# A change to a kernel

A Trainium2 kernel in raw Bass. Each change is traced through the code before it is run; then its result is given, and at the end why.

## The inputs

From the reference program:

~~~python
D_MODEL = 1024
BATCH = 1
SEQ = 512
DEPTH = 2
CHUNK = 64
N_MIXERS = 2
HEAD_SIZE = 64
N_HEADS = D_MODEL // HEAD_SIZE
D_FF = 4 * D_MODEL
CONV_WIDTH = 3
D_DECAY_LORA = 64
D_AAA_LORA = 64
D_MV_LORA = 32
D_GATE_LORA = 160
N_CONV_LAYERS = (DEPTH + 1) // 2
N_RWKV_LAYERS = DEPTH // 2
N_VRES = max(N_RWKV_LAYERS - 1, 0)
N_MOD = 6
NORM_EPS = 1e-6
GN_EPS = 64e-5
N_A_LAYERS = DEPTH // 2
N_B_LAYERS = DEPTH - N_A_LAYERS
GDN_HEADS = 8
GDN_DK = 128
GDN_DV = 128
GDN_KDIM = GDN_HEADS * GDN_DK
GDN_VDIM = GDN_HEADS * GDN_DV
QKV_DIM = 2 * GDN_KDIM + GDN_VDIM
GDN_PROJ_DIM = QKV_DIM + GDN_VDIM + 2 * GDN_HEADS
CONV_WIDTH_2 = 4
SB_HEADS = 8
SB_DH = D_MODEL // SB_HEADS
SB_DIM = SB_HEADS * SB_DH
Q_BLOCK = 128
D_FF_2 = -(-8 * D_MODEL // (3 * 256)) * 256
EPS = 1e-6
_drawn_inputs = setup_inputs
def setup_inputs(seed=0):
    out = dict(first_inputs(seed))
    for name, value in second_inputs(seed + 1).items():
        if name != "x":
            out[name + "_2"] = value
    return out
def setup_inputs(seed=0):
    import zlib
    import numpy as np
    out = dict(_drawn_inputs(seed))
    spreads = {}
    factors = {'rw_w1': 8.0,
     'rw_w2': 8.0,
     'rw_a0': 7.363,
     'rw_a1': 7.137,
     'rw_a2': 7.176,
     'rw_k_k': 2.97,
     'rw_ln_w': 7.011,
     'rw_ln_b': 8.0,
     'attn_norm_2': 5.245,
     'ffn_norm_2': 5.213,
     'gdn_o_gain_2': 8.0,
     'kv_norm_2': 24.507,
     'k_gain_2': 24.186,
     'sb_q_gain_2': 23.656}
    for name, (base, spread) in spreads.items():
        noise = np.random.default_rng([zlib.crc32(name.encode()), seed]).standard_normal(out[name].shape)
        drawn = base * np.exp(spread * noise) if base else spread * noise
        out[name] = __import__('jax').numpy.asarray(drawn.astype(out[name].dtype))
    for name, factor in factors.items():
        out[name] = (out[name] * factor).astype(out[name].dtype)
    return out
~~~

## The kernel

This version passes the check below. Parts that the changes do not touch are left out, as marked.

~~~python
from contextlib import ExitStack
import numpy as np
import concourse.bass as bass
from concourse import mybir
from concourse.alu_op_type import AluOpType as ALU
F32 = mybir.dt.float32
F32R = mybir.dt.float32r
ACT = mybir.ActivationFunctionType
SCRATCH = 4096
P = 128
T = 512
KT = 8
D = 1024
COLS = {}
def _cols():
    at = 0
# ... lines 17 to 91 left out
        self.handle, self.n, self.value, self.final = handle, 0, {}, False
    def up(self, *step):
        self.n += 1
        if not self.final and step in self.value:
            raise ValueError(f"{self.handle.name} {step} counted twice")
        if self.final and self.value.get(step) != self.n:
            raise ValueError(f"{self.handle.name} {step} counted otherwise")
        self.value[step] = self.n
        return self.handle, 1
    def at(self, *step):
        return self.handle, (self.value[step] if self.final else 1)
# ... lines 103 to 106 left out
    def use(self, key, tally, *step, hold=False):
        while self.n % len(self.tiles) in self.held:
            self.n += 1
        i = self.n % len(self.tiles)
        self.n += 1
        if hold:
            self.held.add(i)
        if key in self.turn:
            raise ValueError(f"{key} planned twice")
        self.turn[key] = (i, self.last[i], tally)
        self.last[i] = (tally, step)
    def let_go(self, key):
        self.held.discard(self.turn[key][0])
    def tile(self, key):
        return self.tiles[self.turn[key][0]]
    def free(self, key):
        _, last, tally = self.turn[key]
        return last[0].at(*last[1]) if last else (tally.handle, 0)
class Nothing:
    def then_inc(self, sem, n):
        return self
def nothing(*a, **k):
    return Nothing()
class Dry:
    def __init__(self):
        self.matmul = self.transpose = self.activation = self.table = self.tensor_tensor = nothing
        self.tensor_scalar = self.scalar_tensor_tensor = self.tensor_tensor_scan = self.tensor_copy = nothing
        self.memset = self.dma_start = self.reciprocal = self.tensor_reduce = self.tensor_tensor_reduce = nothing
    def wait_ge(self, sem, value):
        pass
# ... lines 137 to 139 left out
    def wait_ge(self, sem, value):
        if self.reached.get(sem.name, 0) < value:
            self.reached[sem.name] = value
            self.e.wait_ge(sem, value)
# ... lines 144 to 147 left out
class Scalar(Engine):
    def __init__(self, e):
        super().__init__(e)
        self.activation, self.table = e.activation, e.preload_act_table_set
class Vector(Engine):
    def __init__(self, e):
        super().__init__(e)
        self.tensor_tensor, self.tensor_scalar, self.tensor_copy = e.tensor_tensor, e.tensor_scalar, e.tensor_copy
        self.scalar_tensor_tensor, self.tensor_tensor_scan = e.scalar_tensor_tensor, e.tensor_tensor_scan
        self.tensor_tensor_reduce = e.tensor_tensor_reduce
        self.reciprocal, self.tensor_reduce = e.reciprocal, e.tensor_reduce
class Pool(Engine):
    def __init__(self, e):
        super().__init__(e)
        self.tensor_tensor, self.memset = e.tensor_tensor, e.memset
def build(nc, x, cols, crow, tab, w, lo2, out):
    ctx = ExitStack()
    with ctx:
        at = [SCRATCH + 128]
        def place(name, shape, dt, off=None):
            size = 4 * int(np.prod(shape[1:]))
            if off is None:
                off = at[0]
                at[0] += (size + 31) // 32 * 32
            return nc.alloc_sbuf_tensor_at(name, shape, dt, offset=off)
        X = place("X", [P, KT, T], F32)
# ... lines 174 to 189 left out
        RST = place("RST", [P, T], F32)
        ACC = place("ACC", [P, T], F32)
        TMP = place("TMP", [P, 2, T], F32)
        SM = place("SM", [P, 64], F32)
        row_at = at[0]
        CROW = place("CROW", [P, D], F32)
        assert at[0] <= 229368, at[0]
        W0 = place("W0", [P, 16, D], F32, ar_at)
        HX = place("HX", [P, KT, T], F32, hh_at + 16384)
        CSIL = EX[:, 0:KT]
        U = place("U", [P, 2, T + 2], F32, ar_at + 32768 + 16384)
# ... lines 201 to 206 left out
        def eps_col(v):
            a, _ = TAB["eps"]
            return TB[:, a + EPS[v]:a + EPS[v] + 1]
        def tb(name, rows=slice(0, P)):
            a, n = TAB[name]
            return TB[rows, a:a + n]
# ... lines 213 to 215 left out
        PS = [ctx.enter_context(nc.psum_tensor(f"ps{i}", [P, 512], F32)) for i in range(8)]
# ... lines 217 to 227 left out
        mm, norm_mm = tally("dense_summed"), tally("norm_summed")
        scan_mm, gdn_mm, att_mm = tally("scan_summed"), tally("gdn_summed"), tally("att_summed")
        hi, half, out_act = tally("weight_high"), tally("input_high"), tally("out_activated")
        norm_act, square = tally("norm_activated"), tally("squared")
        scan_act, gdn_act, att_act = tally("scan_activated"), tally("gdn_activated"), tally("att_activated")
        lo, ada = tally("weight_low"), tally("modulation_summed")
        norm_vec, out_vec, res = tally("norm_vector"), tally("out_vector"), tally("residual_added")
# ... lines 235 to 278 left out
        big, sml, tmp = Ring(PS[0:4]), Ring(PS[4:8]), Ring([TMP[:, 0, :], TMP[:, 1, :]])
# ... lines 280 to 300 left out
        def vector_low(e, j, part=0, parts=1):
# ... lines 302 to 323 left out
        def vector_scale(e, pos):
# ... lines 325 to 327 left out
            for c, n, tag in ((P, 1, "W"), (P + 64, 4, "A")):
                a = COLS["mu"][0] + 8 * n
                part = tile[:, :, c:c + 64]
                e.tensor_tensor(part, part, CC[:, a:a + 8][:, :, None].broadcast_to((P, KT, 64)),
# ... lines 332 to 339 left out
        def modulation(e, f, tile, before):
# ... lines 341 to 343 left out
            e.tensor_tensor_reduce(out=ADA[:, 2 * d:2 * d + 2, :], in0=tile, in1=CROW[:, :].rearrange("p (a b) -> p a b", a=2),
                                   scale=1.0, scalar=col("ada_b", f), op0=ALU.mult, op1=ALU.add,
# ... lines 346 to 351 left out
        def vector_gain(e, tag, g0, layer, which, s):
# ... lines 353 to 356 left out
            e.scalar_tensor_tensor(out=SM[:, s:s + 8], in0=MOD[:, a:a + 8], scalar=1.0, in1=CC[:, g:g + 8],
# ... lines 358 to 360 left out
                plan_square(tag, k)
        def plan_square(tag, k):
            if k == KT - 1 and tag != "final":
                tmp.use(("square", tag, k), norm_mm, tag)
            else:
                tmp.use(("square", tag, k), sumsq, tag, k)
        def squares_of(tag):
            return ("attn0", "final") if tag == "final" else (tag,)
        def sums_of(tag):
            return EX if tag == "attn0" else ACC
        def scalar_square(e, tag, k):
            for t in squares_of(tag):
                scale = 1.0
                if t == "attn0":
                    scale = SM[:, 56 + k:57 + k]
                    e.wait_ge(*norm_vec.at("both", "root"))
                if k:
                    e.wait_ge(*tmp.free(("square", t, k)))
                e.activation(tmp.tile(("square", t, k)) if k else sums_of(t)[:, :], X[:, k, :], ACT.Square,
                             scale=scale).then_inc(*square.up(t, k))
        def pool_squares(e, tag):
            for k in range(1, KT):
                for t in squares_of(tag):
                    if k == KT - 1 and t != "final":
                        continue
                    e.wait_ge(*square.at(t, k))
                    if k > 1:
                        e.wait_ge(*sumsq.at(t, k - 1))
                    e.tensor_tensor(sums_of(t)[:, :], sums_of(t)[:, :], tmp.tile(("square", t, k)),
                                    ALU.add).then_inc(*sumsq.up(t, k))
        def scalar_both(e):
            g = CC[:, COLS["final_g"][0]:COLS["final_g"][0] + 8]
            e.wait_ge(*norm_vec.at("both", "v"))
            e.activation(SM[:, 48:56], SM[:, 56:64], ACT.Ln).then_inc(*norm_act.up("both", "ln"))
            e.wait_ge(*norm_act.at("both", "ln"))
            e.activation(SM[:, 48:56], SM[:, 48:56], ACT.Exp, scale=-0.5).then_inc(*norm_act.up("both", "exp"))
        def vector_both(e):
            a, b = COLS["final_g"][0], COLS["attn_norm"][0]
            g, v, r, t = CC[:, a:a + 8], SM[:, 56:64], SM[:, 48:56], SM[:, 16:24]
            e.wait_ge(s_cols, 16)
            e.tensor_tensor(v, g, g, ALU.mult).then_inc(*norm_vec.up("both", "g2"))
            e.wait_ge(*norm_vec.at("both", "g2"))
            e.tensor_scalar(v, v, 1e-6, None, ALU.add).then_inc(*norm_vec.up("both", "v"))
            yield
            e.wait_ge(*norm_act.at("both", "exp"))
            e.tensor_tensor(t, r, r, ALU.mult).then_inc(*norm_vec.up("both", "r2"))
            e.wait_ge(*norm_vec.at("both", "r2"))
            e.tensor_tensor(t, t, v, ALU.mult).then_inc(*norm_vec.up("both", "r"))
            e.wait_ge(*norm_vec.at("both", "r"))
            e.tensor_scalar(t, t, -0.5, 1.5, ALU.mult, ALU.add).then_inc(*norm_vec.up("both", "s"))
            e.wait_ge(*norm_vec.at("both", "s"))
            e.tensor_tensor(t, t, r, ALU.mult).then_inc(*norm_vec.up("both", "rstd"))
            e.wait_ge(*norm_vec.at("both", "rstd"))
            e.tensor_tensor(v, v, t, ALU.mult).then_inc(*norm_vec.up("both", "root"))
            e.tensor_tensor(r, g, CC[:, b:b + 8], ALU.mult).then_inc(*norm_vec.up("both", "gain"))
            yield
        def plan_rms(tag):
            sml.use(("rms", tag), norm_vec, tag, "r")
            tmp.use(("rms", tag), norm_vec, tag, "rstd")
        def tensor_rms(e, tag, sums=ACC):
            e.wait_ge(s_tab, 16)
            last = tag == "final"
            e.wait_ge(*sumsq.at(tag, 7 if last else 6))
            e.wait_ge(*sml.free(("rms", tag)))
            o = e.matmul(sml.tile(("rms", tag))[:, :], tb("ones"), sums[:, :], start=True, stop=last)
            if not last:
                e.wait_ge(*square.at(tag, 7))
                o = e.matmul(sml.tile(("rms", tag))[:, :], tb("ones"), tmp.tile(("square", tag, 7)), start=False,
                             stop=True)
            o.then_inc(*norm_mm.up(tag))
        def scalar_rsqrt(e, into, ps, scale, eps, step, *key):
            n = into.shape[0]
            e.activation(into, ps, ACT.Ln, scale=scale, bias=eps_col(eps)[0:n]).then_inc(*step.up(*key, "ln"))
            e.wait_ge(*step.at(*key, "ln"))
            e.activation(into, into, ACT.Exp, scale=-0.5).then_inc(*step.up(*key, "exp"))
        def vector_rsqrt(e, into, also, ps, scale, eps, step, *key):
            e.scalar_tensor_tensor(out=also, in0=ps, scalar=eps / scale, in1=into, op0=ALU.add,
                                   op1=ALU.mult).then_inc(*step.up(*key, "r"))
            e.wait_ge(*step.at(*key, "r"))
            e.scalar_tensor_tensor(out=also, in0=also, scalar=-0.5 * scale, in1=into, op0=ALU.mult,
                                   op1=ALU.mult).then_inc(*step.up(*key, "s"))
            e.wait_ge(*step.at(*key, "s"))
            e.scalar_tensor_tensor(out=into, in0=also, scalar=1.5, in1=into, op0=ALU.add,
                                   op1=ALU.mult).then_inc(*step.up(*key, "rstd"))
        def scalar_rms(e, tag, eps=1e-6):
            e.table("natural_log_exp_and_others")
            e.wait_ge(*norm_mm.at(tag))
            scalar_rsqrt(e, RST[:, :], sml.tile(("rms", tag))[:, :], 1.0 / D, eps, norm_act, tag)
        def vector_rms(e, tag, eps=1e-6):
            e.wait_ge(*norm_act.at(tag, "exp"))
            if tag == "sb":
                e.tensor_scalar(EX[:, :], sml.tile(("rms", tag))[:, :], 1e-6 / D, 1e-12, ALU.mult,
                                ALU.add).then_inc(*norm_vec.up(tag, "eps"))
            e.wait_ge(*tmp.free(("rms", tag)))
            vector_rsqrt(e, RST[:, :], tmp.tile(("rms", tag)), sml.tile(("rms", tag))[:, :], 1.0 / D, eps,
                         norm_vec, tag)
        def plan_split(tag):
            for k in range(KT):
                tmp.use(("split", tag, k), norm_vec, tag, "lo", k)
        def vector_split(e, tag, gcol, bcol, of=None, ks=range(KT)):
            def low(k):
                e.wait_ge(*half.at(tag, k))
# ... lines 463 to 471 left out
            for k in ks:
                e.wait_ge(*tmp.free(("split", tag, k)))
                e.scalar_tensor_tensor(out=tmp.tile(("split", tag, k)), in0=X[:, k, :], scalar=gcol(k),
                                       in1=RST[:, :], op0=ALU.mult,
# ... lines 476 to 481 left out
        def scalar_split(e, tag, bcol, free, of=None, ks=range(KT)):
            if free and not of:
                e.wait_ge(*mm.at(*free))
            for k in ks:
# ... lines 486 to 488 left out
                e.activation(HH[:, k, :], tmp.tile(("split", tag, k)), ACT.Identity,
                             bias=bcol(k) if bcol else 0.0).then_inc(*half.up(tag, k))
        def split_high(tag):
            return lambda k: half.at(tag, k)
        def split_low(tag):
            return lambda k: norm_vec.at(tag, "lo", k)
        def tensor_group(e, tag, n, group, k, H, L, high, low, ring=None):
# ... lines 496 to 505 left out
            for m in group:
                ps, cs = ring.tile((tag, m)), slice(P * (m - first), P * (m - first) + P)
                e.matmul(ps[:, :], wh[:, k, cs], H[:, k, :], start=(k == 0), stop=False)
                e.matmul(ps[:, :], wl[:, k, cs], H[:, k, :], start=False, stop=False)
            if n == 0:
                e.wait_ge(*low(k))
            for m in group:
                ps, cs = ring.tile((tag, m)), slice(P * (m - first), P * (m - first) + P)
                o = e.matmul(ps[:, :], wh[:, k, cs], L[:, k, :], start=False, stop=(k == kt - 1))
# ... lines 515 to 518 left out
        def tensor_dense(e, tag, H, L, high, low, after=None, hooked=True, begun=(0,), norm=None, first=0):
            for n, j in enumerate(J[tag]):
                if n < first:
                    continue
# ... lines 523 to 525 left out
                for group in ([tiles] if n == 0 else [[m] for m in tiles]):
                    for k in range(begun[n] if n < len(begun) else 0, kt):
                        if norm and n == 0 and k == kt - 1:
                            tensor_rms(e, norm)
# ... lines 530 to 533 left out
        def plan_residual(tag, squares):
            for n, j in enumerate(J[tag]):
                plan_take(j)
                per = shape(j)[2] // P
                for m in range(n * per, n * per + per):
                    big.use((tag, m), res, tag, m)
                    for t in squares_of(squares) if squares and m else ():
                        plan_square(t, m)
        def vector_residual(e, tag, gcol, layer, which, then=None):
            for m, ks in residual_turns(tag, then):
                if m % (8 // len(J[tag])) == 0:
                    vector_take(e, ("take", J[tag][m * len(J[tag]) // 8]))
                for k in ks[0]:
                    vector_low_input(e, then, k)
                ps = big.tile((tag, m))
                e.wait_ge(*mm.at(tag, m))
                if gcol:
                    e.wait_ge(*ada.at(48 * layer + 8 * which + m))
                    e.scalar_tensor_tensor(out=X[:, m, :], in0=ps[:, :], scalar=gcol(m), in1=X[:, m, :],
                                           op0=ALU.mult, op1=ALU.add).then_inc(*res.up(tag, m))
                else:
                    e.tensor_tensor(X[:, m, :], X[:, m, :], ps[:, :], ALU.add).then_inc(*res.up(tag, m))
                for k in ks[1]:
                    vector_low_input(e, then, k)
        def vector_low_input(e, tag, k):
            e.wait_ge(*half.at(tag, k))
            e.scalar_tensor_tensor(out=HL[:, k, :], in0=X[:, k, :], scalar=UNSCALED[tag](k),
                                   in1=HH[:, k, :].bitcast(F32), op0=ALU.mult,
                                   op1=ALU.subtract).then_inc(*norm_vec.up(tag, "lo", k))
        UNSCALED = {"ffn0": lambda k: col("ffn_norm", k), "ffn1": lambda k: col("ffn_norm", 8 + k),
# ... lines 564 to 568 left out
                elif tag in ("gout", "so"):
                    yield m, (range(7), (7,)) if m == 7 else ((), ())
                else:
                    yield m, ((), (m,))
        def scalar_residual(e, tag, squares, then=None, before=None):
            for m, ks in residual_turns(tag, then):
                if m % (8 // len(J[tag])) == 0:
                    scalar_take(e, ("take", J[tag][m * len(J[tag]) // 8]))
                for k in ks[0]:
                    scalar_high_input(e, then, k, read(tag, (tag, 7), k))
                if squares or then:
                    e.wait_ge(*res.at(tag, m))
                if squares:
                    scalar_square(e, squares, m)
                for k in ks[1]:
                    scalar_high_input(e, then, k, mm.at(*before) if before else mm.at(tag, 7))
        def scalar_high_input(e, tag, k, free):
            e.wait_ge(*free)
            e.activation(HH[:, k, :], X[:, k, :], ACT.Identity, scale=UNSCALED[tag](k)).then_inc(*half.up(tag, k))
        def plan_conv():
            plan_rms("conv")
            for k in range(3):
                sml.use(("shift", k), norm_act, "shift", k)
            plan_split("conv")
            for n, j in enumerate(J["conv_in"]):
# ... lines 594 to 602 left out
            plan_residual("conv_out", "mlp0")
        def conv_ring(m):
            return sml if m in (4, 5) else big
# ... lines 606 to 609 left out
        def tensor_shift(e, k):
            e.wait_ge(s_ad[k], 32)
            e.wait_ge(*sml.free(("shift", k)))
            for q in range(KT):
                o = e.matmul(sml.tile(("shift", k))[:, 0:1], W0[:, k, P * q:P * q + P], CSIL[:, q:q + 1],
                             start=(q == 0), stop=(q == KT - 1))
            o.then_inc(*norm_mm.up("shift", k))
        def tensor_conv(e):
            e.wait_ge(s_tab, 16)
            e.wait_ge(*sml.free(("rms", "conv")))
            e.wait_ge(*norm_vec.at("conv", "sum", KT - 1))
            e.matmul(sml.tile(("rms", "conv"))[:, :], tb("ones"), ACC[:, :], start=True,
                     stop=True).then_inc(*norm_mm.up("conv"))
            e.wait_ge(*norm_act.at("silu columns"))
# ... lines 624 to 633 left out
            tensor_dense(e, "conv_out", GH, GL, conv_high, conv_low)
        def first_shift(k):
            return norm_act.at("shift", k) if k < 3 else ada.at(k)
        def scalar_conv(e):
            for k in range(KT):
                e.wait_ge(s_x[k // 2], 16)
                e.activation(HX[:, k, :] if k else ACC[:, :], X[:, k, :], ACT.Square).then_inc(*square.up("conv", k))
            e.wait_ge(s_row, 16)
            e.activation(CROW[:, :], CROW[:, :], ACT.Silu).then_inc(*norm_act.up("silu"))
            e.wait_ge(s_cols, 16)
            c0 = COLS["c"][0]
            e.activation(CSIL, CC[:, c0:c0 + KT], ACT.Silu).then_inc(*norm_act.up("silu columns"))
            scalar_rms(e, "conv")
            scalar_high(e, 0)
            for k in range(KT):
                g = col("norm_g", k)
                e.wait_ge(*ada.at(KT + k))
                e.activation(SM[:, 8 + k:9 + k], MOD[:, 8 + k:9 + k], ACT.Identity, scale=g,
                             bias=g).then_inc(*norm_act.up("gain", k))
                if k < 3:
                    e.wait_ge(*norm_mm.at("shift", k))
                    e.activation(MOD[:, k:k + 1], sml.tile(("shift", k))[:, 0:1], ACT.Identity,
                                 bias=col("ada_b", k)).then_inc(*norm_act.up("shift", k))
                e.wait_ge(*first_shift(k))
                e.wait_ge(*norm_vec.at("conv", "t", k))
                e.activation(HH[:, k, :], tmp.tile(("split", "conv", k)), ACT.Identity,
                             bias=modcol(0, 0, k)).then_inc(*half.up("conv", k))
# ... lines 661 to 664 left out
            for n, j in enumerate(J["conv_in"]):
                scalar_take(e, ("take", j))
                for m in (2 * n, 2 * n + 1):
# ... lines 668 to 673 left out
                    elif m % 6 in (4, 5):
                        e.wait_ge(*out_vec.at("y", m))
                        e.wait_ge(*norm_mm.at("shift", 2))
# ... lines 677 to 679 left out
        def vector_first(e, f):
            e.wait_ge(*norm_act.at("silu"))
# ... lines 682 to 684 left out
        def vector_first_low(e, k):
            e.wait_ge(*half.at("conv", k))
# ... lines 687 to 690 left out
        def vector_conv(e):
            for k in range(1, KT):
                e.wait_ge(*square.at("conv", k))
# ... lines 694 to 700 left out
            for k in range(KT):
                e.wait_ge(*tmp.free(("split", "conv", k)))
                e.wait_ge(*norm_act.at("gain", k))
                e.scalar_tensor_tensor(out=tmp.tile(("split", "conv", k)), in0=X[:, k, :], scalar=SM[:, 8 + k:9 + k],
                                       in1=RST[:, :], op0=ALU.mult,
# ... lines 706 to 718 left out
            for n, j in enumerate(J["conv_in"]):
                vector_take(e, ("take", j))
                for m in (2 * n, 2 * n + 1):
# ... lines 722 to 725 left out
                    if m % 6 in (1, 3):
# ... lines 727 to 730 left out
                        e.tensor_tensor(U[:, f, 2:T + 2], ps[:, :], tmp.tile(("gate", m - 1)),
# ... lines 732 to 735 left out
                        e.tensor_scalar(CV[:, f, :], U[:, f, 0:T], col("conv_w", k), None,
                                        ALU.mult).then_inc(*out_vec.up("c0", m))
                        for q in (1, 2):
                            e.wait_ge(*out_vec.at(f"c{q - 1}", m))
                            e.scalar_tensor_tensor(out=CV[:, f, :], in0=U[:, f, q:q + T],
                                                   scalar=col("conv_w", 8 * q + k), in1=CV[:, f, :], op0=ALU.mult,
                                                   op1=ALU.add).then_inc(*out_vec.up(f"c{q}", m))
                    elif m % 6 in (4, 5):
                        e.wait_ge(*out_vec.at("c2", 6 * (m // 6) + 1 + 2 * f))
                        e.tensor_tensor(CV[:, f, :], CV[:, f, :], ps[:, :],
                                        ALU.mult).then_inc(*out_vec.up("y", m))
                        e.wait_ge(*out_act.at("conv_hi", k))
                        e.tensor_tensor(GL[:, k, :], CV[:, f, :], GH[:, k, :].bitcast(F32),
                                        ALU.subtract).then_inc(*out_vec.up("conv_lo", k))
            vector_residual(e, "conv_out", lambda m: modcol(0, 2, m), 0, 2)
        def pool_conv(e):
            e.wait_ge(*ada.at(2 * KT - 1))
            e.memset(U[:, :, 0:2], 0.0).then_inc(*scan_pool.up("pad"))
            pool_squares(e, "mlp0")
        def load_first(e, k):
            for f in (KT + k, k):
                e.dma_start(W0[:, f, :], w["ada"][f // 2, :, D * (f % 2):D * (f % 2) + D]).then_inc(s_ad[k], 16)
        def plan_up(tag):
            for n, j in enumerate(J[tag]):
                plan_take(j)
                for m in (2 * n, 2 * n + 1):
                    big.use((tag, m), out_act, tag, "relu", m)
# ... lines 763 to 767 left out
        def scalar_up(e, tag, before):
            for n, j in enumerate(J[tag]):
                scalar_take(e, ("take", j))
                for m in (2 * n, 2 * n + 1):
# ... lines 772 to 776 left out
                    e.activation(t, t, ACT.Square).then_inc(*out_act.up(tag, "square", m))
                    e.wait_ge(*out_act.at(tag, "square", m))
                    e.wait_ge(*mm.at(*before))
                    e.activation(GH[:, m, :], t, ACT.Identity).then_inc(*out_act.up(tag, "high", m))
        def vector_up(e, tag):
            for n, j in enumerate(J[tag]):
# ... lines 783 to 806 left out
        def vector_mlp(e, a):
            s = 16 + 16 * a
            vector_gain(e, f"mlp{a}", 16 * a + 8, a, 4, s)
            both = vector_both(e) if a else iter(())
# ... lines 811 to 838 left out
        def vector_gate(e, tag, norm):
            for n, j in enumerate(J[tag]):
                vector_take(e, ("take", j))
                if n == 0 and norm:
                    vector_rms(e, norm)
                    e.wait_ge(*norm_vec.at(norm, "rstd"))
# ... lines 845 to 850 left out
                e.tensor_tensor(t, t, RST[:, :], ALU.mult).then_inc(*out_vec.up(tag, "rescaled", n))
# ... lines 852 to 863 left out
        def tensor_swiglu(e, a):
            for g in range(2):
                tensor_dense(e, f"gu{a}{g}", HH, HL, split_high(f"ffn{a}"), split_low(f"ffn{a}"),
                             norm=None if g else f"ffn{a}")
# ... lines 868 to 916 left out
        def tensor_lora(e):
# ... lines 918 to 922 left out
            for k in range(KT):
                e.wait_ge(*half.at("h", k))
# ... lines 925 to 938 left out
            for k in range(KT):
                e.wait_ge(*half.at("mixG", k))
# ... lines 941 to 953 left out
            tensor_rms(e, "rwkv")
# ... lines 955 to 965 left out
        def scalar_projections(e):
            scalar_rms(e, "rwkv")
            scalar_take(e, ("take", J["lora"][0]))
            e.wait_ge(*mm.at("down01", 7))
            for k in range(KT):
                e.wait_ge(*norm_vec.at("ht", k))
                e.activation(HT[:, k, 1:T + 1], tmp.tile(("ht", k)), ACT.Identity,
                             bias=modcol(1, 0, k)).then_inc(*half.up("ht", k))
                e.wait_ge(*half.at("ht", k))
                e.wait_ge(*scan_pool.at("first"))
                e.activation(PH[:, k, :], HT[:, k, :], ACT.Identity).then_inc(*half.up("h", k))
# ... lines 977 to 996 left out
        def vector_mix(e, tag, n):
            def low(k):
                e.wait_ge(*half.at("mix" + tag, k))
# ... lines 1000 to 1012 left out
        def vector_projections(e):
            vector_gain(e, "rwkv", 16, 1, 1, 24)
            vector_rms(e, "rwkv")
            e.wait_ge(*norm_vec.at("rwkv", "rstd"))
            def low(k):
                e.wait_ge(*half.at("h", k))
                e.tensor_tensor(PL[:, k, :], HT[:, k, :], PH[:, k, :].bitcast(F32),
                                ALU.subtract).then_inc(*norm_vec.up("h", "lo", k))
            for k in range(KT):
                e.wait_ge(*tmp.free(("ht", k)))
                e.scalar_tensor_tensor(out=tmp.tile(("ht", k)), in0=X[:, k, :], scalar=SM[:, 24 + k:25 + k],
                                       in1=RST[:, :], op0=ALU.mult, op1=ALU.mult).then_inc(*norm_vec.up("ht", k))
# ... lines 1025 to 1039 left out
        def pool_projections(e):
            e.wait_ge(*mm.at("down01", 7))
            e.memset(HT[:, :, 0:1], 0.0).then_inc(*scan_pool.up("first"))
            e.wait_ge(*scan_pool.at("first"))
            for k in range(KT):
                e.wait_ge(*half.at("ht", k))
# ... lines 1046 to 1057 left out
        for b, (one, two) in enumerate((even, odd)):
# ... lines 1059 to 1237 left out
                o = e.matmul(prep_b.tile(("at", m))[rows(hh), 64 * c:64 * c + 64], RI[b][rows(hh), c, 128:192],
                             tb("idk", rows(hh)), start=True, stop=True)
# ... lines 1240 to 1271 left out
        def scalar_pre(e, m):
# ... lines 1273 to 1283 left out
            e.wait_ge(*scan_vec.at("sums", m))
            e.activation(T0, T6, ACT.Square).then_inc(*scan_act.up("kk2", m))
# ... lines 1286 to 1293 left out
            e.activation(DI, h64(T1), ACT.Exp, scale=-NE).then_inc(*scan_act.up("ep", m))
            e.activation(T3, T1, ACT.Exp, scale=NE).then_inc(*scan_act.up("em", m))
# ... lines 1296 to 1304 left out
            e.activation(RH[b][:, :, 64:128], h64(prep_b.tile(("at", m))[:, :]),
                         ACT.Copy).then_inc(*scan_act.up("at", m))
# ... lines 1307 to 1321 left out
        def vector_pre(e, m):
# ... lines 1323 to 1334 left out
            e.tensor_tensor_scan(T1, RM[:, :], T0, 0.0, ALU.mult, ALU.add).then_inc(*scan_vec.up("sums", m))
# ... lines 1336 to 1369 left out
            e.tensor_reduce(MEAN, v3, mybir.AxisListType.X, ALU.add).then_inc(*scan_vec.up("mean", m))
# ... lines 1371 to 1384 left out
            e.tensor_tensor(TT[b][:, :, :], BG[b][:, :, 128:192], over(tb2("up"), 8),
                            ALU.mult).then_inc(*scan_vec.up("t00", m))
# ... lines 1387 to 1395 left out
        def pool_pre(e, m):
# ... lines 1397 to 1418 left out
            for g in range(2):
                e.wait_ge(*scan_vec.at("gb", m, g))
                e.tensor_tensor(BG[b][:, 4 * g:4 * g + 4, 64:192], BG[b][:, 4 * g:4 * g + 4, 64:192],
                                over(tb("rwm"), 4), ALU.mult).then_inc(*scan_pool.up("masked", m, g))
# ... lines 1423 to 1428 left out
            e.tensor_tensor(TT[b][:, :, :], TT[b][:, :, :], over(tb("idk"), 8), ALU.add).then_inc(*scan_pool.up("t0", m))
# ... lines 1430 to 1554 left out
        def scalar_post(e, m):
# ... lines 1556 to 1564 left out
            e.activation(F1, PY[:, :], ACT.Square).then_inc(*scan_act.up("y2", m))
# ... lines 1566 to 1575 left out
        def vector_post(e, m):
# ... lines 1577 to 1601 left out
            e.tensor_reduce(SSQ, h64(F1), mybir.AxisListType.X, ALU.add).then_inc(*scan_vec.up("ssq", m))
            yield
            yield
            e.wait_ge(*scan_act.at("tail", m, "exp"))
# ... lines 1606 to 1624 left out
        def tensor_wo(e, n):
            if n < 2:
                return
            e.wait_ge(*lo.at(J["wo"][0]))
            for k in range(3):
                tensor_group(e, "wo", 0, [0, 1], k, HH, HL, scan_high, scan_low)
            yield
            for k in range(3, 7):
                tensor_group(e, "wo", 0, [0, 1], k, HH, HL, scan_high, scan_low)
# ... lines 1634 to 1657 left out
            tensor_dense(e, "wo", HH, HL, scan_high, scan_low, begun=(7,))
# ... lines 1659 to 1672 left out
        def pool_rwkv(e):
            pool_projections(e)
            e.wait_ge(*norm_vec.at("mixv", "t", 7))
            e.memset(RM[:, :], 1.0).then_inc(*scan_pool.up("ones"))
            e.wait_ge(*scan_pool.at("ones"))
# ... lines 1678 to 1841 left out
        def tensor_project(e, h):
            for n, j in enumerate(J[f"gin{h}"]):
                wh, wl = halves(j)
                for r in (2 * n, 2 * n + 1):
# ... lines 1846 to 1848 left out
                    for k in range(KT):
                        e.wait_ge(*norm_vec.at("attn0", "lo", k))
# ... lines 1851 to 1893 left out
        def tensor_sums(e, h, r):
            sq = SETS[h % 2][("e", "w")[r]]
            e.wait_ge(*gdn_b.free(("sums", h)))
            e.wait_ge(*gdn_act.at("square", h, r))
            for c2 in range(4):
                o = e.matmul(gdn_b.tile(("sums", h))[:, 4 * r + c2:4 * r + c2 + 1], sq[:, P * c2:P * c2 + P],
                             tb("ones")[:, 0:1], start=True, stop=True)
            if r:
                o.then_inc(*gdn_mm.up("sums", h))
        def tensor_head(e, h):
# ... lines 1904 to 1921 left out
            for c2, p in PAIRS:
                cs = slice(P * c2 + 64 * p, P * c2 + 64 * p + 64)
# ... lines 1924 to 1929 left out
            for c2 in range(4):
                cs = slice(P * c2, P * c2 + P)
# ... lines 1932 to 1942 left out
            for lev in range(1, GDN_LEVELS):
# ... lines 1944 to 1950 left out
                if lev == 1:
                    e.wait_ge(*gdn_act.at("silu", h, 2))
                    e.wait_ge(*gdn_b.free(("vt", h)))
                    for c2 in range(4):
                        cs = slice(P * c2, P * c2 + P)
# ... lines 1956 to 2023 left out
            for c2 in range(4):
                cs = slice(P * c2, P * c2 + P)
# ... lines 2026 to 2032 left out
        def scalar_head(e, h):
# ... lines 2034 to 2037 left out
            for r in range(3):
# ... lines 2039 to 2043 left out
                if r < 2:
# ... lines 2045 to 2047 left out
                    e.activation((SQ, SK)[r][:, :], dst[r], ACT.Square).then_inc(*gdn_act.up("square", h, r))
# ... lines 2049 to 2054 left out
            e.activation(tiny(h, 3), tiny(h, 1), ACT.Ln).then_inc(*gdn_act.up("norm", h, "ln"))
            e.wait_ge(*gdn_act.at("norm", h, "ln"))
            e.activation(tiny(h, 3), tiny(h, 3), ACT.Exp, scale=-0.5).then_inc(*gdn_act.up("norm", h, "exp"))
# ... lines 2058 to 2080 left out
            e.activation(WT[:, :], OT[:, :], ACT.Square).then_inc(*gdn_act.up("osq", h))
# ... lines 2082 to 2085 left out
            e.activation(tiny(h, 7), tiny(h, 7), ACT.Exp, scale=-0.5).then_inc(*gdn_act.up("o", h, "exp"))
# ... lines 2087 to 2097 left out
        def vector_head(e, h):
# ... lines 2099 to 2127 left out
            ps = gdn_b.tile(("sums", h))
            e.wait_ge(*gdn_mm.at("sums", h))
            e.tensor_scalar(sk, ps[:, 4:8], 1e-6, None, ALU.add).then_inc(*gdn_vec.up("sk", h))
            e.tensor_scalar(qs, ps[:, 0:4], DT2 / P, DT2 / P * 1e-6, ALU.mult,
                            ALU.add).then_inc(*gdn_vec.up("sums", h))
# ... lines 2133 to 2141 left out
            e.wait_ge(*gdn_act.at("norm", h, "exp"))
            newton(e, nk, nk2, sk, "norm", h)
            e.wait_ge(*gdn_vec.at("norm", h, "rstd"))
# ... lines 2145 to 2152 left out
            e.tensor_tensor(TTh[:, :, :], AL[:, :, 64:128], bc(tg2("up")), ALU.mult).then_inc(*gdn_vec.up("t00", h))
# ... lines 2154 to 2203 left out
            e.tensor_reduce(f, v4(WT[:, :]), mybir.AxisListType.X, ALU.add).then_inc(*gdn_vec.up("osum", h))
# ... lines 2205 to 2207 left out
            e.wait_ge(*gdn_act.at("o", h, "exp"))
# ... lines 2209 to 2218 left out
        def pool_head(e, h):
# ... lines 2220 to 2224 left out
            e.wait_ge(*gdn_mm.at("sums", h))
# ... lines 2226 to 2232 left out
            e.tensor_tensor(TTh[:, :, :], TTh[:, :, :], bc(tb("idk")), ALU.add).then_inc(*gdn_pool.up("t0", h))
# ... lines 2234 to 2247 left out
        def tensor_gdn(e):
            project = tensor_project(e, 0)
            tensor_rms(e, "attn0", EX)
            tensor_dense(e, "ab", HH, HL, split_high("attn0"), split_low("attn0"))
            tensor_rms(e, "final")
# ... lines 2253 to 2256 left out
            e.wait_ge(*sml.free(("gc",)))
            e.wait_ge(*sml.free(("betas",)))
# ... lines 2259 to 2273 left out
        def scalar_out(e, k):
            e.wait_ge(*mm.at("gin7", 3))
            e.wait_ge(*gdn_vec.at("of", k))
            e.activation(HH[:, k, :], OF[:, k, :], ACT.Identity).then_inc(*half.up("o", k))
            yield
        def scalar_gdn(e):
# ... lines 2280 to 2289 left out
            e.activation(t[0:8, :], t[0:8, :], ACT.Exp, scale=-1.0).then_inc(*gdn_act.up("exp"))
            e.wait_ge(*gdn_act.at("exp"))
            e.activation(t[0:8, :], t[0:8, :], ACT.Ln, bias=1.0).then_inc(*gdn_act.up("ln"))
            e.activation(GC[0:8, 192:193], col("a_log")[0:8], ACT.Exp).then_inc(*gdn_act.up("a"))
            e.wait_ge(*norm_vec.at("attn0", "t", 7))
# ... lines 2295 to 2306 left out
        def vector_out(e, k):
            e.wait_ge(*half.at("o", k))
# ... lines 2309 to 2311 left out
        def vector_gdn(e):
# ... lines 2313 to 2326 left out
            for c in range(8):
                cs = slice(64 * c, 64 * c + 64)
                o = e.tensor_tensor_scan(GG[0:8, cs], tb("ones")[0:8, 0:64], t[0:8, cs], 0.0, ALU.mult, ALU.add)
            o.then_inc(*gdn_vec.up("decay cum"))
            vector_rms(e, "final")
            e.wait_ge(*norm_vec.at("final", "rstd"))
            for k in range(KT):
                e.scalar_tensor_tensor(out=X[:, k, :], in0=X[:, k, :], scalar=col("final_g", k), in1=RST[:, :],
                                       op0=ALU.mult, op1=ALU.mult).then_inc(*norm_vec.up("final", "x", k))
# ... lines 2336 to 2338 left out
            e.tensor_copy(GC[:, 32:64], sml.tile(("betas",))[:, 0:32]).then_inc(*gdn_vec.up("betas"))
            e.tensor_copy(GC[:, 0:32], sml.tile(("gc",))[:, 0:32])
            e.tensor_copy(GC[:, 64:128], sml.tile(("gc",))[:, 64:128]).then_inc(*gdn_vec.up("columns"))
# ... lines 2342 to 2353 left out
        def pool_gdn(e):
            e.wait_ge(*mm.at("down11", 7))
# ... lines 2356 to 2375 left out
        RCOL = MOD[:, 0:4]
# ... lines 2377 to 2407 left out
        def tensor_norm(e, tag, m):
            e.wait_ge(*att_act.at(tag, "square", m))
            e.wait_ge(*sml.free((tag, m)))
            e.matmul(sml.tile((tag, m))[:, :], tb("ones"), SQ[:, m % 2, :], start=True,
                     stop=True).then_inc(*att_mm.up(tag, m))
        def scalar_norm(e, tag, m):
# ... lines 2414 to 2418 left out
            e.activation(into, into, ACT.Exp, scale=-0.5).then_inc(*att_act.up(tag, m, "exp"))
# ... lines 2420 to 2424 left out
        def vector_norm(e, tag, m):
            into, rstd, s = NORMED[tag][0], SQ[:, m % 2, :], tmp.tile((tag, m))
            e.wait_ge(*att_act.at(tag, m, "exp"))
# ... lines 2428 to 2440 left out
        def scalar_normed(e, tag):
            for n, j in enumerate(J[tag]):
                scalar_take(e, ("take", j))
                for m in (2 * n, 2 * n + 1):
# ... lines 2445 to 2453 left out
                    e.activation(SQ[:, m % 2, :], big.tile((tag, m))[:, :],
                                 ACT.Square).then_inc(*att_act.up(tag, "square", m))
        def vector_normed(e, tag):
            into, gain = NORMED[tag]
            for n, j in enumerate(J[tag]):
                vector_take(e, ("take", j))
                for m in (2 * n, 2 * n + 1):
                    if m == 1 and tag == "kk":
                        vector_rms(e, "sb")
                        e.wait_ge(*norm_vec.at("sb", "eps"))
# ... lines 2464 to 2466 left out
                    e.wait_ge(*att_act.at(tag, "square", m))
                    e.tensor_scalar(into[:, m, :], big.tile((tag, m))[:, :], col(gain), None,
                                    ALU.mult).then_inc(*att_vec.up(tag, "gain", m))
        def tensor_attend(e):
            for t in range(-1, len(ATTEND) + 3):
# ... lines 2472 to 2477 left out
                for h, j in unit(t - 3):
                    e.wait_ge(*att_act.at("exp", h, j))
# ... lines 2480 to 2496 left out
        def scalar_attend(e):
            for t in range(len(ATTEND) + 5):
                for h, j in unit(t):
# ... lines 2500 to 2506 left out
                    e.activation(L, L, ACT.Exp, scale=-1.0).then_inc(*att_act.up("abs exp", h, j))
                    e.wait_ge(*att_act.at("abs exp", h, j))
                    e.activation(L, L, ACT.Ln, bias=1.0).then_inc(*att_act.up("ln", h, j))
                for h, j in unit(t - 2):
# ... lines 2511 to 2516 left out
                    e.activation(ATT[h % 4][:, 0:w_], score_b.tile(("z", h, j))[:, 0:w_],
                                 ACT.Exp).then_inc(*att_act.up("exp", h, j))
# ... lines 2519 to 2522 left out
        def vector_attend(e):
            for t in range(len(ATTEND) + 5):
                for h, j in unit(t - 1):
# ... lines 2526 to 2531 left out
                    e.tensor_tensor(L[:, 0:P], L[:, 0:P], tb("cap"), ALU.min).then_inc(*att_vec.up("fail", h, j))
# ... lines 2533 to 2546 left out
        def tensor_sb(e):
            tensor_dense(e, "kk", HH, HL, split_high("kv"), split_low("kv"),
                         lambda m: tensor_norm(e, "kk", m - 1) if m else None, norm="sb")
            for n, j in enumerate(J["vv"]):
                wh, wl = halves(j)
                e.wait_ge(*lo.at(j))
                for i in range(4 * n, 4 * n + 4):
                    ps, ts = big.tile(("vv", i)), slice(P * (i % 4), P * (i % 4) + P)
                    e.wait_ge(*big.free(("vv", i)))
                    if i == 0:
                        e.wait_ge(*norm_vec.at("sb", "rstd"))
                        e.wait_ge(*sml.free(("rcol",)))
# ... lines 2559 to 2576 left out
        def scalar_sb(e):
            scalar_normed(e, "kk")
            for n, j in enumerate(J["vv"]):
                scalar_take(e, ("take", j))
                for i in range(4 * n, 4 * n + 4):
# ... lines 2582 to 2588 left out
                    e.activation(VT[:, i % 4, 256 * n:256 * n + 256], big.tile(("vv", i))[:, 0:256], ACT.Identity,
                                 scale=RCOL[:, i % 4:i % 4 + 1]).then_inc(*out_act.up("vv", i))
# ... lines 2591 to 2799 left out
~~~

## The check

Each version is built for the chip and then run in the instruction-level simulator with its race detector on. The run must end, and the outputs must be finite and agree with the reference within bounds. A version can fail by a data race, a semaphore race, a deadlock, NaN or inf, wrong values, a read of memory that it has not written, or a refusal by the build. The simulator fills memory that was never written with NaN and refuses most reads of bytes that still belong to an earlier tile. The race detector takes semaphore waits and drains, with what follows from them, as order. Queue order serves between TensorE's matmuls and transposes, except in the row-tile case below; on another engine it does not order a compute instruction's write after an earlier compute instruction's read, whatever the distance. It also counts as data races, when nothing orders them, two engines on one PSUM bank and 32-partition quadrant, reads included; two matmuls from different row tiles of one tiling mode into one bank and quadrant; and two Pool instructions in which different Q7 cores both read or both write the same 16 partitions, the cores being counted from each operand's start partition. A wait on an engine's compute instruction covers its earlier compute instructions. Most reads of SBUF or PSUM bytes last written under another tensor's name are refused, padding included.

## Change 1, to the kernel above

~~~diff
--- before.py
+++ after.py
@@ -159,7 +159,7 @@
 class Pool(Engine):
     def __init__(self, e):
         super().__init__(e)
-        self.tensor_tensor, self.memset = e.tensor_tensor, e.memset
+        self.tensor_tensor, self.memset, self.tensor_scalar = e.tensor_tensor, e.memset, e.tensor_scalar
 def build(nc, x, cols, crow, tab, w, lo2, out):
     ctx = ExitStack()
     with ctx:
@@ -750,6 +750,7 @@
             vector_residual(e, "conv_out", lambda m: modcol(0, 2, m), 0, 2)
         def pool_conv(e):
             e.wait_ge(*ada.at(2 * KT - 1))
+            e.tensor_scalar(U[:, :, 0:2], U[:, :, 0:2], 1.0, -0.5, ALU.add, ALU.pow)
             e.memset(U[:, :, 0:2], 0.0).then_inc(*scan_pool.up("pad"))
             pool_squares(e, "mlp0")
         def load_first(e, k):
~~~

### Trace

1. Hunk by hunk.
 - Hunk 1: `Pool.__init__` also binds `self.tensor_scalar = e.tensor_scalar`. It touches no buffer or semaphore.
 - Hunk 2: in `pool_conv`, between `e.wait_ge(*ada.at(2 * KT - 1))` and the `memset`, Pool gets `e.tensor_scalar(U[:, :, 0:2], U[:, :, 0:2], 1.0, -0.5, ALU.add, ALU.pow)`. It reads and writes in place 128 partitions x 2 rows x 2 fp32, with no increment and no wait of its own.

2. Hunk 1: does the name exist in both passes of the builder? `Dry` already sets `self.tensor_scalar = ... = nothing`, so a planning pass accepts the call. `Vector` binds `e.tensor_scalar` in the same way from its engine. The binding itself closes on those lines.

3. Hunk 2, tally: does the new instruction shift a count? It carries no `.then_inc`. `scan_pool.up("pad")` still sits on the `memset`, so its value is the same, and every waiter on "pad" sees the same number. No deadlock or semaphore race comes from counts.

4. Operand legality. U is SBUF, placed by `place("U", [P, 2, T + 2], F32, ar_at + 32768 + 16384)`; Pool may use SBUF, and PSUM is not involved. The access steps partitions only in dim 0, with 2 rows of stride 514 and 2 elements, all fp32 and 4-byte aligned. Whether Pool accepts `ALU.pow` in this instruction is a point on which the Trainium skill does not say; no printed line refuses it. This stays a small open risk of a build refusal.

5. Who writes the bytes that are read, and under which name? U starts 49152 bytes past `ar_at`. `W0 = place("W0", [P, 16, D], F32, ar_at)` starts at `ar_at` with slots of 1024 x 4 = 4096 bytes, so 49152 / 4096 = 12: U begins exactly at W0 slot 12.
 - `U[:, 0, 0:2]` is bytes 49152 to 49160, which is `W0[:, 12, 0:2]`.
 - `U[:, 1, 0:2]` starts 514 x 4 = 2056 bytes later, at 51208 to 51216, which is `W0[:, 12, 514:516]`.
 
 U itself runs 4112 bytes, to 53264, reaching 16 bytes into slot 13.

6. The loader by hand. `load_first` does `for f in (KT + k, k)` and writes `W0[:, f, :]`. At k = 0 it fills slots 8 and 0, at k = 4 slots 12 and 4, at k = 7 slots 15 and 7. Slot 12 is therefore filled by DMA under the name W0, over all 1024 columns.

7. Could U have been written under its own name before? The printed writers of U are the `memset` in `pool_conv`, which follows the new line, and `e.tensor_tensor(U[:, f, 2:T + 2], ...)` in `vector_conv`, which starts at column 2 and never covers columns 0 and 1. The wait `ada.at(2 * KT - 1)` places the Pool block after the modulation sums which consume W0 slots 12 and 13; it protects the overwrite of W0, but writes nothing to U. The body of `vector_first` is partly left out, yet its purpose is to work on the loaded tile, and no printed line gives columns 0:2 of U a write as U. So the new read meets bytes last written under W0, which the check refuses. The later `memset` cannot cure it, since the read comes before it.

8. Would the value matter otherwise? The numbers are modulation weights plus 1, raised to -0.5, then overwritten with 0.0 by the `memset`. Nothing reads the result in between, so neither NaN nor wrong values would reach an output if the sequence ran in order.

9. Neighbours on Pool. The `memset` writes the same bytes the `tensor_scalar` has just read and written. No wait stands between them and the new instruction increments nothing. The check states that on engines other than TensorE queue order does not order a write after an earlier read. Is it a Q7 cross-core clash? Both operands start at partition 0, so core k serves partitions 16k to 16k+15 in both, and the cross-core rule is not met. The write-after-read is still unordered as the detector counts it, a second fault.

10. Other neighbours. `pool_squares(e, "mlp0")` works on ACC and the tmp tiles, so it does not touch U. The DMA into slot 12 is consumed before `ada` reaches the last sum, so the new write over W0 adds no hazard beyond the `memset`'s own.

11. Weighing. The first fault met is the read by `tensor_scalar` itself: U columns 0:2 were never written as U and hold W0's DMA data, on every schedule. The unordered pair with the `memset` is met one instruction later and ranks second as a data race. A refusal over `pow` on Pool is an unproved third. The forecast is a refused read.

Verdict before the run: it reads memory that it has not written, or goes out of bounds (chance of passing: 4 in 100).

### Result

The version was refused by the build.

~~~text
AssertionError: tensor_scalar on nc.gpsimd: op0=add and op1=pow must each be one of bypass, add, subtract, mult, max, min, is_equal, is_gt, is_ge, is_le, is_lt, the Pool engine's TENSOR_SCALAR op set (neuron-cc: NCC_IXCG966 "Instruction engine check failed (Pool)"; a bit-vector op pair is a Vector-engine-only form there, NCC_IBIR766). not_equal and the bit-vector ops run on nc.vector.tensor_scalar; divide, pow, mod and abs_max on neither engine's tensor_scalar
  line 2721, in build: @block.gpsimd
  line 2723, in _: pool_program(Pool(e))
  line 2668, in pool_program: pool_conv(e)
  line 753, in pool_conv: e.tensor_scalar(U[:, :, 0:2], U[:, :, 0:2], 1.0, -0.5, ALU.add, ALU.pow)
~~~

## Trying a fix

The message refuses the instruction itself: `tensor_scalar` on `nc.gpsimd` takes each of op0 and op1 from a listed set. `op0=add` is in it, `op1=pow` is not. Line 753 of change 1 passes `ALU.pow`, so the build stops before any simulation. Steps 4 and 11 of the trace held this only as a small risk. Moving the line to Vector does not help, since the message excludes `pow` there too. A repair that keeps this `tensor_scalar` with two operations has to supply a listed second operation. It must also close what the refusal hid: U columns 0:2 last written as W0 (steps 5 to 7), and the `memset` not ordered behind the read (step 9). The pads must still end at 0.0, so the arithmetic belongs between two memsets. `mult` keeps both constants.

~~~diff
--- before.py
+++ after.py
@@ -751,5 +751,9 @@
         def pool_conv(e):
             e.wait_ge(*ada.at(2 * KT - 1))
-            e.tensor_scalar(U[:, :, 0:2], U[:, :, 0:2], 1.0, -0.5, ALU.add, ALU.pow)
+            e.memset(U[:, :, 0:2], 0.0).then_inc(*scan_pool.up("pad cleared"))
+            e.wait_ge(*scan_pool.at("pad cleared"))
+            e.tensor_scalar(U[:, :, 0:2], U[:, :, 0:2], 1.0, -0.5, ALU.add,
+                            ALU.mult).then_inc(*scan_pool.up("pad scaled"))
+            e.wait_ge(*scan_pool.at("pad scaled"))
             e.memset(U[:, :, 0:2], 0.0).then_inc(*scan_pool.up("pad"))
             pool_squares(e, "mlp0")
~~~

Both operations are now in the listed set. The first `memset` writes exactly the bytes that are read, under U's name and behind the old wait on `ada`; a wait then orders the read, and another orders the last `memset`, which leaves 0.0. The new risk is the count: "pad" becomes the third step of `scan_pool` instead of the first. Waiters that use `at("pad")` follow it; a left-out literal count would not, which is unlikely given the tallies. Chance of passing: 93 in 100.

The patched version passed the check.

The pass confirms that `mult` is accepted and that the changed count of "pad" disturbs no waiter, which the try could only call likely over left-out lines; the patched version was not run on a chip. The patch cures the refusal. It gives up `pow` and the W0 data as operand, and adds a `memset` and two waits. No run tested those alone, so the hidden read and order faults stay unproven. No other printed place needs mending.

## Why change 1 failed

The deciding rule is the build's operand rule: each ALU operation of a `tensor_scalar` has to belong to the set of the engine that issues it. It comes from the message, and memory, shape and address play no part in it. The dry pass could not catch the fault, because `Dry` sets `tensor_scalar` to `nothing`, which accepts any arguments. Before the change, `Pool.__init__` itself bound only `tensor_tensor` and `memset`, and no printed line gave Pool a `tensor_scalar`. The new binding alone is harmless.

On a chip. The build refuses this version, so no program exists and nothing reaches a chip.

The trace in hindsight. Step 4 went wrong. It reached the deciding point, "Whether Pool accepts `ALU.pow` in this instruction", and left it "a small open risk"; step 11 then ranked it third as "unproved". The printed kernel uses `ALU.pow` nowhere: its reciprocal square roots use `ACT.Ln`, then `ACT.Exp` with `scale=-0.5`, often refined by further steps on Vector. That was a hint, not proof. Step 11 also ranked in the wrong order: a refusal by the build comes before any simulated read, so it had to be weighed ahead of steps 5 to 9.

Steps 2 and 3 hold: the names resolve and the counts stay right. The read of U bytes last written as W0 (steps 5 to 7) and the unordered `memset` (step 9) were never simulated in the failing version. The patched version removes both along with the refusal, so its pass does not show which of them the check would have reported.

To carry over. When a change adds a Pool `tensor_scalar`, check each ALU op against that engine's op set before tracing memory or order; by the message, `pow` is accepted by neither Pool's nor Vector's `tensor_scalar`.
